# A change to a kernel

A Trainium2 kernel in raw Bass. Each change is traced through the code before it is run; then its result is given, and at the end why.

## The inputs

From the reference program:

~~~python
D_MODEL = 1024
BATCH = 1
SEQ = 512
DEPTH = 1
DEC_BATCH = 1
DEC_SEQ = 32
PAST_LEN = 256
CHUNK = 64
EPS = 1e-6
MLA_HEADS = 8
Q_LORA = 256
KV_LORA = 128
NOPE_DIM = 64
ROPE_DIM = 32
V_DIM = 64
ROPE_THETA = 10000.0
QBLK = 128
GLA_HEADS = 4
GLA_DK = 128
GLA_DV = 256
GATE_RANK = 16
GATE_TEMP = 16.0
GLA_BLOCK = 16
N_GROUPS = 4
EXPERTS_PER_GROUP = 8
N_EXPERTS = 32
TOP_K = 2
EXPERT_FF = 512
ROUTE_BLOCK = 128
IN_SPLITS = (Q_LORA, KV_LORA, ROPE_DIM, GLA_HEADS * GLA_DK, GLA_HEADS * GLA_DK, GLA_HEADS * GLA_DV, GATE_RANK, GLA_HEADS * GLA_DV, D_MODEL, D_MODEL)
IN_COLS = Q_LORA + KV_LORA + ROPE_DIM + 2 * GLA_HEADS * GLA_DK + 2 * GLA_HEADS * GLA_DV + GATE_RANK + 2 * D_MODEL
kernel_name = "streaming_mla_gla_hier_moe"
~~~

The reference program's inputs, by name, type and shape:

~~~text
x_prompt: float32 [1, 512, 1024]
x_sample: float32 [1, 32, 1024]
cache_ckv: float32 [1, 1, 256, 128]
cache_krope: float32 [1, 1, 256, 32]
state_gla: float32 [1, 1, 4, 128, 256]
w_in: float32 [1, 1024, 5552]
g_norm_mix: float32 [1, 1024]
g_qnorm: float32 [1, 256]
w_uq: float32 [1, 256, 768]
g_kvnorm: float32 [1, 128]
w_ukv: float32 [1, 128, 1024]
w_gate2: float32 [1, 16, 512]
b_gate2: float32 [1, 512]
g_gla_norm: float32 [1, 256]
w_branch_a: float32 [1, 512, 1024]
w_branch_b: float32 [1, 1024, 1024]
w_out: float32 [1, 1024, 1024]
g_norm_ffn: float32 [1, 1024]
w_router_group: float32 [1, 1024, 4]
b_router_group: float32 [1, 4]
w_router_expert: float32 [1, 1024, 32]
b_router_expert: float32 [1, 32]
w_exp_gate: float32 [1, 32, 1024, 512]
w_exp_up: float32 [1, 32, 1024, 512]
w_exp_down: float32 [1, 32, 512, 1024]
g_norm_final: float32 [1024]
~~~

## The kernel

This version passes the check below. Parts that the changes do not touch are left out, as marked.

~~~python
from contextlib import ExitStack
import numpy as np
import concourse.bass as bass
from concourse import mybir
ALU = mybir.AluOpType
ACT = mybir.ActivationFunctionType
AX = mybir.AxisListType
F32 = mybir.dt.float32
F32R = mybir.dt.float32r
BF16 = mybir.dt.bfloat16
U32 = mybir.dt.uint32
I32 = mybir.dt.int32
P = 128
D = 1024
SEQ, DEC, PAST = 512, 32, 256
TOK = SEQ + DEC
HALF = TOK // 2
NT = 5
ROWS = [P, P, P, P, DEC]
KD = D // P
EPS = 1e-6
HEADS, Q_LORA, KV_LORA, NOPE, ROPE, VD = 8, 256, 128, 64, 32, 64
QK = NOPE + ROPE
# ... lines 24 to 29 stand in the diff
NOVER = (2 * TOK) // (SLOTS + 1)
# ... lines 31 to 38 stand in the diff
COLS = {}
_c = 0
# ... lines 41 to 52 left out
def shape_constants():
    c = np.zeros((P, NCONST), np.float32)
    def put(name, a):
        at, n = CONST_AT[name]
# ... lines 57 to 62 left out
    half = ROPE // 2
# ... lines 64 to 66 left out
    rope = np.zeros((P, TOK), np.float32)
# ... lines 68 to 111 left out
NRAW, NHIGH, NSPLIT = 3, 3, 2
# ... lines 113 to 115 left out
def outputs():
    o = []
    for n, (k, j) in enumerate(WT):
# ... lines 119 to 121 left out
        if (k, j) == ("uq", 1):
            o += [("V", b, None) for b in range(7)] + [("K", hp, None) for hp in range(2)]
            for u in range(len(UNITS)):
                if u in KEYS_AT:
                    o.append(("K", KEYS_AT[u], None))
                part = fill_part(u)
# ... lines 128 to 152 left out
        self.eng, self.sem, self.n = eng, sem, 0
# ... lines 154 to 158 left out
def hT_high(nc, act, i, hTf_ready, hT_hi, hT_f, hT_hi_ready):
    act.wait_ge(hTf_ready, i + 1)
    nc.scalar.copy(hT_hi[:, :, i * P:i * P + ROWS[i]], hT_f[i][:, :, 0:ROWS[i]]).then_inc(hT_hi_ready, 1)
def run_pairs(eng, pair):
    pair(0, 0)
# ... lines 164 to 169 stand in the diff
    tok = slice(i * P, i * P + ROWS[i])
    engine.tensor_tensor(hT_lo[:, :, tok], hT_f[i][:, :, 0:ROWS[i]], hT_hi[:, :, tok].bitcast(F32),
# ... lines 172 to 176 left out
def _build(nc, t, ctx):
    def sem(name):
        return ctx.enter_context(nc.semaphore(name))
    def flat(name):
        return t[name].rearrange("a b c -> (a b) c")
    BASE = 16512
    class Region:
        def __init__(self, at):
            self.at = at
        def __call__(self, name, shape, dt=F32, after=None):
            n = 1
            for s in shape[1:]:
                n *= s
            size = n * mybir.dt.size(dt)
            h = nc.alloc_sbuf_tensor_at(name, shape, dt, offset=self.at)
            self.at += (size + 31) // 32 * 32
            return h
    R = Region(BASE)
    X = R("x_rows", [P, NT, D])
# ... lines 196 to 209 left out
    g_fin = R("g_fin", [P, D])
# ... lines 211 to 213 left out
    st_x = R("st_x", [P, 6, NT])
    meta = R("meta", [1, NOVER + 1], I32)
    G1 = R("gather_at", [P, NBLK])
    S1 = R("scatter_at", [P, NBLK])
# ... lines 218 to 223 stand in the diff
    wlo = [R(f"wlo{n}", [P, D], F32R) for n in range(NSPLIT)]
    HT = R.at
    hT_hi = R("hT_hi", [P, KD, TOK], F32R)
    hT_lo = R("hT_lo", [P, KD, TOK], F32R)
    ARENA = R.at
    LAST = 229344
    A = Region(ARENA)
# ... lines 231 to 284 left out
    S_smp = nc.alloc_sbuf_tensor_at("S_smp", [P, GH, DV], F32, offset=LAST - 4096)
# ... lines 286 to 312 left out
    K_ = Region(RING)
    xsb = K_("xsb", [P, D])
    xsT = K_("xsT", [P, KD, P])
    hg = K_("hg", [P, 2, FF])
    hT2 = K_("hT2", [P, 2, 4, SLOTS])
    yo = K_("yo", [P, 2, FF])
    W_ = Region(K_.at)
    parts = [W_(f"we{n}", [P, 4096]) for n in range(3 * NSETS)]
    we = [parts[1:4], parts[4:7], [parts[0], parts[7], parts[8]]]
    PART = 16384
    assert K_.at + PART >= HT and K_.at + 6 * PART <= YT and K_.at + 7 * PART <= MG and W_.at >= F_.at
    RT = W_.at
# ... lines 325 to 330 left out
    q_i = M_("q_i", [P, 2 * NT, NBLK], BF16)
    q_c = M_("q_c", [P, NT, NBLK], BF16)
# ... lines 333 to 341 stand in the diff
        at, n = CONST_AT[name]
        return cst[0:rows, at:at + n]
    proj = ctx.enter_context(nc.psum_tensor("proj", [P, 2, 2, 512], F32))
    bank = ctx.enter_context(nc.psum_tensor("bank", [P, 4, 512], F32))
    rows = nc.dram_tensor("token_rows", (TOK, D), F32, kind="Internal").ap()
    ys = nc.dram_tensor("expert_out", (4 * TOK, FF), F32, kind="Internal").ap()
# ... lines 348 to 350 left out
    w_eu = t["w_exp_up"].rearrange("a e (p k) f -> (a e) p (k f)", p=P)
# ... lines 352 to 358 stand in the diff
    we_loaded = [[sem(f"we_loaded{s}_{n}") for n in range(3)] for s in range(NSETS)]
    up_done = sem("up_done")
    silu_done = sem("silu_done")
    act_done = [sem(f"act_done{s}") for s in range(2)]
    hT2_done = sem("hT2_done")
# ... lines 364 to 370 stand in the diff
    xT_ready = sem("xT_ready")
# ... lines 372 to 443 left out
    xsb_set = sem("xsb_set")
    dispatched = sem("dispatched")
    all_stored = sem("all_stored")
    more_idx = sem("more_idx")
    meta_ready = sem("meta_ready")
    xs_loaded = sem("xs_loaded")
    xsT_done = sem("xsT_done")
    xsT_copied = sem("xsT_copied")
    more_x = sem("more_x")
    more_w = sem("more_w")
    more_xT = sem("more_xT")
    more_xT_copied = sem("more_xT_copied")
    more_up = sem("more_up")
# ... lines 457 to 460 left out
    more_down = sem("more_down")
# ... lines 462 to 464 left out
    comb_done = sem("comb_done")
    comb_rms = sem("comb_rms")
    comb_inv = sem("comb_inv")
    y_scaled = sem("y_scaled")
    y_ready = sem("y_ready")
    y_last = sem("y_last")
# ... lines 471 to 477 stand in the diff
    consts_set = sem("consts_set")
    act_seq, dve_seq = sem("act_seq"), sem("dve_seq")
    def chunk_views(L, c):
        ns = L // SUB
        n0 = GH * ns * L
        n1 = GH * L
        def part(at, n):
# ... lines 485 to 491 left out
    T_ = Region(RT)
# ... lines 493 to 498 left out
    rT = T_("rT", [P, NT, NE])[:, :, :]
    O1 = T_("O1", [P, NT, NE])[:, :, :]
    O2 = T_("O2", [P, NT, NE])[:, :, :]
# ... lines 502 to 505 left out
    cum = [T_(f"cum{n}", [P, NE])[:, :] for n in range(2)]
    nb = T_("nb", [P, NE])[:, :]
    nb8 = T_("nb8", [P, NE, 8])[:, :, :]
# ... lines 509 to 514 stand in the diff
    @block.sync
    def _(sp):
        def weight_source(n):
            kind, j = WT[n]
            dst = raw[n % NRAW]
            if kind == "kr":
                d3 = dst[:, :].rearrange("p (k c) -> p k c", k=KD)
                src = w_in.rearrange("(k p) c -> p k c", p=P)
# ... lines 523 to 525 left out
            if kind == "uq":
                d4 = dst[:, :].rearrange("p (k h c) -> p k h c", k=2, h=4)
                src = w_uq.rearrange("(k p) (h c) -> p k h c", p=P, c=QK)
# ... lines 529 to 537 left out
        def load_weights(n):
            if n >= NRAW:
                sp.wait_ge(w_split, n - NRAW + 1)
# ... lines 541 to 547 stand in the diff
                sp.dma_start(g_q[:, :], t["g_q_cols"]).then_inc(const_loaded, 16)
# ... lines 549 to 554 left out
        for part in range(2):
            sp.dma_start(w_kv[:, part * FF:(part + 1) * FF].rearrange("p (h c) -> p h c", c=NOPE),
                         w_ukv.rearrange("p (h t c) -> p t h c", t=2, c=NOPE)[:, part]).then_inc(kv_loaded, 16)
# ... lines 558 to 561 left out
        sp.dma_start(b_rt[:, 0:GROUPS], t["b_router_group"].to_broadcast([P, GROUPS])).then_inc(sides_loaded, 16)
        sp.dma_start(b_rt[:, GROUPS:], t["b_router_expert"].to_broadcast([P, NE])).then_inc(sides_loaded, 16)
        sp.dma_start(w_rt[:, :, 0:GROUPS], flat("w_router_group").rearrange("(k p) c -> p k c", p=P)).then_inc(sides_loaded, 16)
        sp.dma_start(w_rt[:, :, GROUPS:GROUPS + NE], flat("w_router_expert").rearrange("(k p) c -> p k c", p=P)).then_inc(sides_loaded, 16)
        for n in range(NRAW, len(WT)):
            load_weights(n)
            if n == WT_INDEX["gr", EARLY_GR]:
                sp.wait_ge(out_copied, 1)
                sp.dma_start(t["ckv_prompt"].rearrange("a b (c p) d -> p (a b c) d", p=P), obuf[:, 0:4, :]).then_inc(lat_stored, 16)
# ... lines 571 to 577 stand in the diff
                sp.dma_start(t["gla_prompt"].rearrange("a b h p v -> p (a b h) v"), S_st[:, :, :]).then_inc(S_stored, 16)
                sp.wait_ge(S_ready, 5)
                sp.dma_start(t["gla_sample"].rearrange("a b h p v -> p (a b h) v"), S_smp[:, :, :]).then_inc(S_stored, 16)
            if 0 <= n - WT_INDEX["ga", 6] < NT:
# ... lines 582 to 597 stand in the diff
            sp.wait_ge(h2_ready, i + 1)
            sp.dma_start(rows[i * P:i * P + ROWS[i], :], h2[0:ROWS[i], i, :]).then_inc(rows_stored, 16)
# ... lines 600 to 604 left out
        def next_weights(it, u):
            s = u % NSETS
            sp.wait_ge(up_done, it * (2 * NSETS) + u + 1)
            load_expert(s, 0, it * (2 * NSETS) + u + NSETS)
            load_expert(s, 1, it * (2 * NSETS) + u + NSETS)
            sp.wait_ge(down_done, it * (2 * NSETS) + u + 1)
            load_expert(s, 2, it * (2 * NSETS) + u + NSETS)
        full, rest = divmod(NE - NSETS, 2 * NSETS)
# ... lines 613 to 621 stand in the diff
            with sp.Fori(0, NOVER) as b:
                with sp.If(b < n_more):
                    e = sp.value_load(meta[0:1, bass.ds(b, 1)], min_val=0, max_val=NE - 1)
# ... lines 625 to 643 stand in the diff
    @block.gpsimd
    def _(pool):
# ... lines 646 to 672 left out
                low_output(h)
# ... lines 674 to 681 stand in the diff
            pool.indirect_dma_start(out=ys[:, :], out_offset=bass.IndirectOffsetOnAxis(ap=sidx[s][:, 0:1], axis=0),
                                    in_=yo[:, s, :], in_offset=None, bounds_check=4 * TOK - 1, oob_is_err=False)\
                .then_inc(done, 16)
        pool.sem_inc(more_free, 1)
        pool.wait_ge(blk_ready, 1)
        for c in range(2):
            nc.gpsimd.tensor_tensor(q_i[:, c * NT:(c + 1) * NT, :], is_blk[:, c * NT:(c + 1) * NT, :],
                                    con("tok_i").unsqueeze(2).to_broadcast([P, NT, NBLK]), ALU.mult)
        nc.gpsimd.tensor_tensor(q_c[:, :, :], is_blk[:, NT:, :], con("valid").unsqueeze(2).to_broadcast([P, NT, NBLK]),
# ... lines 691 to 728 stand in the diff
        emitted = [0]
# ... lines 730 to 789 left out
        for half in range(2):
# ... lines 791 to 795 left out
        for half in range(2):
# ... lines 797 to 894 left out
        for c in range(NT):
            L = ROWS[c]
# ... lines 897 to 903 left out
        def decays(c):
            L = ROWS[c]
# ... lines 906 to 932 left out
        for c in range(NT):
            L = ROWS[c]
# ... lines 935 to 999 left out
        for j in range(EARLY_A, 8):
# ... lines 1001 to 1007 stand in the diff
            for half in range(2):
                mm = pe.matmul(bank[0:64, 2 + half, 0:HALF], w_rt[:, j, :], yT[:, j, half * HALF:(half + 1) * HALF],
                               start=(j == 0), stop=(j == KD - 1))
# ... lines 1011 to 1045 left out
        at = bank[:, 3, 0:NBLK]
# ... lines 1047 to 1050 left out
            mm = pe.matmul(bank[:, 2, 0:NBLK], lanes[:, NT + i, :], q_c[:, i, :], start=(i == 0), stop=(i == NT - 1))
        mm.then_inc(maps_done, 1)
# ... lines 1053 to 1061 stand in the diff
                               start=(k == 0), stop=(k == KD - 1))
            mm.then_inc(done, 1)
        def turn_hidden(s, done):
            hidden = hg[0:SLOTS, s, :].rearrange("l (p k) -> l k p", k=4)
# ... lines 1066 to 1073 stand in the diff
            mm.then_inc(done, 1)
# ... lines 1075 to 1083 stand in the diff
                for part in range(2):
                    pe.wait_ge(we_loaded[u % NSETS][part], it * 32 + 16 * (u // NSETS) + 16)
                up(s, slice(s * SLOTS, (s + 1) * SLOTS), w[0], w[1], up_done)
            for s in range(2):
                u = 2 * m + s
                pe.wait_ge(consts_set, 1)
                pe.wait_ge(act_done[s], it * NSETS + m + 1)
                turn_hidden(s, hT2_done)
                pe.wait_ge(hT2_copied[s], it * NSETS + m + 1)
# ... lines 1093 to 1116 stand in the diff
        need = [0] * NRAW
        def high(n):
# ... lines 1119 to 1121 left out
            nc.scalar.copy(whi[n % NHIGH][:, 0:c], raw[n % NRAW][:, 0:c]).then_inc(w_high, 1)
# ... lines 1123 to 1131 left out
        def root_mean_square(junk, src, out, done):
            step(nc.scalar.activation(junk, src, ACT.Square, accum_out=out))
            step.settle()
            nc.scalar.activation(out, out, ACT.Sqrt, scale=1.0 / D, bias=eps_col[0:out.shape[0], :]).then_inc(done, 1)
# ... lines 1136 to 1142 stand in the diff
        for i in range(NT):
            hT_high(nc, act, i, hTf_ready, hT_hi, hT_f, hT_hi_ready)
# ... lines 1145 to 1148 left out
        def output_gate(j):
            o, ps = out_of("gr", j)
            nc.scalar.activation(halves(grs[:, j, :]), ps, ACT.Silu).then_inc(proj_read[o % 2], 1)
# ... lines 1152 to 1176 left out
        def keys(hp):
# ... lines 1178 to 1182 left out
            for a in range(2):
                last = nc.scalar.copy(kcat[hp % 2][0:NOPE, a, :].rearrange("p (c k) -> p c k", c=2),
# ... lines 1185 to 1236 left out
        for c in range(NT):
            L = ROWS[c]
# ... lines 1239 to 1246 left out
        def copy_decays(c):
            L = ROWS[c]
# ... lines 1249 to 1254 left out
        def exponentials(c):
            L = ROWS[c]
# ... lines 1257 to 1280 left out
        for c in range(NT):
            L = ROWS[c]
# ... lines 1283 to 1353 left out
        nc.scalar.activation(st_x[:, 1, :], st_x[:, 1, :], ACT.Sqrt, scale=1.0 / D, bias=eps_col[:, :]).then_inc(x2_rms, 1)
        act.wait_ge(x2_inv, 1)
        for i in range(NT):
            r = ROWS[i]
            act.wait_ge(x2_ready, i + 1)
            nc.scalar.mul(h2[0:r, i, :], X[0:r, i, :], st_x[0:r, 4, i:i + 1]).then_inc(h2_ready, 1)
# ... lines 1360 to 1363 left out
        def pair(it, m):
            for s in range(2):
# ... lines 1366 to 1388 stand in the diff
        step = Steps(dve, dve_seq)
# ... lines 1390 to 1407 left out
        v.memset(w_rt[:, :, GROUPS + NE:], 0.0)
# ... lines 1409 to 1414 stand in the diff
            dve.wait_ge(x_rms, i + 1)
            inverse(st_x[0:r, 3, i:i + 1], st_x[0:r, 0, i:i + 1])
            v.tensor_scalar(xn[i % 2][0:r, :], X[0:r, i, :], st_x[0:r, 3, i:i + 1], None, ALU.mult).then_inc(xn_ready, 1)
# ... lines 1418 to 1420 left out
        for i in range(NT):
            r = ROWS[i]
            dve.wait_ge(xT_ready, i + 1)
            for b in range(2):
                src = bank[:, 2 * (i % 2) + b, :].rearrange("p (k c) -> p k c", k=4)[:, :, 0:r]
                last = v.tensor_tensor(hT_f[i][:, 4 * b:4 * b + 4, 0:r], src,
                                       g_mix[:, 4 * b:4 * b + 4].unsqueeze(2).to_broadcast([P, 4, r]), ALU.mult)
            last.then_inc(hTf_ready, 1)
# ... lines 1429 to 1443 left out
        for dst, c0, n in ((0, 0, SEQ), (SEQ + PAST, SEQ, DEC)):
            last = v.scalar_tensor_tensor(ckvA[:, dst:dst + n], kvr[:, c0:c0 + n], g_kv[:, 0:1], rk[:, c0:c0 + n],
# ... lines 1446 to 1451 left out
            step(v.tensor_tensor(rtmp[64:96, 0, :], src[64:96], con("rope")[64:96], ALU.mult))
            step(v.tensor_tensor(rtmp[64:96, 1, :], src[96:128], con("rope")[96:128], ALU.mult))
# ... lines 1454 to 1508 left out
        for c in range(NT):
            L = ROWS[c]
# ... lines 1511 to 1516 left out
        def exponents(c):
            L = ROWS[c]
# ... lines 1519 to 1534 left out
        def decayed(c):
            L = ROWS[c]
# ... lines 1537 to 1580 left out
        for c in range(NT):
            L = ROWS[c]
# ... lines 1583 to 1644 left out
        def bc(ap, n):
            return ap.unsqueeze(2).to_broadcast([P, NT, n])
        def row(name, n):
            return con(name).unsqueeze(1).to_broadcast([P, NT, n])
        def run(ins):
            step(ins)
            step.settle()
# ... lines 1652 to 1702 left out
        for c, O in enumerate((O1, O2)):
# ... lines 1704 to 1729 left out
        def gather_numbers(q, done):
            for s in range(2):
                cols = bass.ds(q * 2 + s, 1) if not isinstance(q, int) else slice(2 * q + s, 2 * q + s + 1)
                lane = slice(s * SLOTS, (s + 1) * SLOTS)
                last = v.tensor_scalar(gidx[lane, :], G1[lane, cols], 1.0, None, ALU.mult)
            last.then_inc(done, 1)
        gather_numbers(0, gidx_ready)
# ... lines 1737 to 1742 stand in the diff
            v.tensor_copy(hT2[:, s, :, :], bank[:, 2 + s, 0:4 * SLOTS].rearrange("p (k l) -> p k l", k=4)).then_inc(done, 1)
        def turned_rows(done):
            for b in range(2):
                last = v.tensor_tensor(xsT[:, 4 * b:4 * b + 4, :], bank[:, b, :].rearrange("p (k l) -> p k l", k=4),
                                       g_rows[:, 4 * b:4 * b + 4].unsqueeze(2).to_broadcast([P, 4, P]), ALU.mult)
            last.then_inc(done, 1)
        def pair(it, m):
            dve.wait_ge(xsT_done, it * NSETS + m + 1)
            turned_rows(xsT_copied)
            gather_numbers(it * NSETS + m + 1, gidx_ready)
            for s in range(2):
                dve.wait_ge(silu_done, it * (2 * NSETS) + 2 * m + s + 1)
                gated(s, act_done[s])
            for s in range(2):
                e = it * (2 * NSETS) + 2 * m + s
                dve.wait_ge(hT2_done, e + 1)
                hidden_copy(s, hT2_copied[s])
                dve.wait_ge(down_done, e + 1)
                if m:
                    dve.wait_ge(ys_stored[s], it * (16 * NSETS) + 16 * m)
                v.tensor_copy(yo[:, s, :], proj[:, s, 1, :])
# ... lines 1764 to 1775 stand in the diff
                    v.tensor_scalar(sidx[0][:, :], S1[:, bass.ds(b + NE, 1)], 1.0, None, ALU.mult)
                    v.tensor_scalar(gidx[0:SLOTS, :], G1[0:SLOTS, bass.ds(b + NE, 1)], 1.0, None, ALU.mult).then_inc(more_idx, 1)
# ... lines 1778 to 1780 left out
                    gated(0, more_act)
                    dve.wait_ge(more_hT, b + 1)
# ... lines 1783 to 1806 stand in the diff
OUTS = [("y_prompt", (1, SEQ, D)), ("y_sample", (1, DEC, D)), ("ckv_prompt", (1, 1, SEQ, KV_LORA)),
        ("krope_prompt", (1, 1, SEQ, ROPE)), ("gla_prompt", (1, 1, GH, DK, DV)), ("ckv_sample", (1, 1, DEC, KV_LORA)),
        ("krope_sample", (1, 1, DEC, ROPE)), ("gla_sample", (1, 1, GH, DK, DV))]
def kernel(**inputs):
# ... lines 1811 to 1813 left out
    arrays = {n: np.ascontiguousarray(inputs[n]) for n in INS}
    arrays["shape_constants"] = shape_constants()
# ... lines 1816 to 1821 stand in the diff
        t[n] = nc.dram_tensor(f"out_{n}", shape, F32, kind="ExternalOutput").ap()
# ... lines 1823 to 1825 left out
~~~

## The check

Each version is built for the chip and then run in the instruction-level simulator with its race detector on. The run must end, and the outputs must be finite and agree with the reference within bounds. A version can fail by a data race, a semaphore race, a deadlock, NaN or inf, wrong values, a read of memory that it has not written, or a refusal by the build. The simulator fills memory that was never written with NaN and refuses most reads of bytes that still belong to an earlier tile.

## Change 1, to the kernel above

~~~diff
--- before.py
+++ after.py
@@ -24,6 +24,7 @@
 ATT_SCALE = float(1.0 / np.sqrt(QK))
 GH, DK, DV, RANK = 4, 128, 256, 16
 SUB = 32
+POOL_FINAL = 3
 GROUPS, PER_GROUP, NE, FF = 4, 8, 32, 512
 SLOTS = 64
 NMAIN = NE * SLOTS
@@ -31,8 +32,9 @@
 NBLK = NE + NOVER
 PAIRS = NE // 2
 NSETS = 3
-ROUNDS = (PAIRS - 1) // NSETS
-assert ROUNDS * NSETS + 1 == PAIRS
+ROUNDS = (PAIRS - 2) // NSETS
+LATE_PAIRS = PAIRS - 2 - ROUNDS * NSETS
+SPARE = (NE - 3) % NSETS
 KEYS = SEQ + PAST + DEC
 BIG = 1e30
 EXP_CAP = 80.0
@@ -164,6 +166,8 @@
     with eng.Fori(0, ROUNDS) as it:
         for m in range(1, NSETS + 1):
             pair(it, m)
+    for m in range(1, LATE_PAIRS + 1):
+        pair(ROUNDS, m)
 DVE_LOW = (1, 3)
 def hT_low(engine, eng, i, hT_hi_ready, hT_hi, hT_lo, hT_f, hT_ready):
     eng.wait_ge(hT_hi_ready, i + 1)
@@ -218,6 +222,7 @@
     gidx = R("gidx", [P, 1], U32)
     sidx = [R(f"sidx{n}", [P, 1], U32) for n in range(2)]
     gate = R("gate", [P, 2, NT])
+    last_gates = R("last_gates", [P, NT, 2])
     RING = R.at
     raw = [R(f"raw{n}", [P, D]) for n in range(NRAW)]
     whi = [R(f"whi{n}", [P, D], F32R) for n in range(NHIGH)]
@@ -333,9 +338,9 @@
     lanes = M_("lanes", [P, 2 * NT, P], BF16)
     vacant = M_("vacant", [P, NBLK])
     assert M_.at <= K_.at
-    Z_ = Region(K_.at + PART)
-    zc = [Z_(f"zc{n}", [P, 2, D]) for n in range(NT)]
-    zo = [Z_(f"zo{n}", [P, D]) for n in range(NT)]
+    zc_at = (W_.at - 9 * PART, W_.at - 9 * PART + PART // 2, W_.at - 2 * PART, W_.at - 3 * PART // 2, W_.at - PART)
+    zc = [nc.alloc_sbuf_tensor_at(f"zc{n}", [P, 2, D], F32, offset=at) for n, at in enumerate(zc_at)]
+    assert [parts.index(p) for p in we[SPARE]] == [0, 7, 8]
     def gate_home(n, j):
         return sg1 if n else sg0 if j < EARLY_A else sg2
     def con(name, rows=P):
@@ -352,7 +357,7 @@
     w_ed = t["w_exp_down"].rearrange("a e (p k) f -> (a e) p (k f)", p=P)
     def x_src(i):
         return flat("x_prompt")[i * P:(i + 1) * P, :] if i < 4 else flat("x_sample")
-    x_loaded = [sem(f"x_loaded{i}") for i in range(NT)]
+    rows_loaded = [sem(f"rows_loaded{i}") for i in range(NT)]
     w_loaded = [sem(f"w_loaded{n}") for n in range(NRAW)]
     proj_read = [sem(f"proj_read{n}") for n in range(2)]
     y_stored = sem("y_stored")
@@ -364,7 +369,15 @@
     hT2_copied = [sem(f"hT2_copied{s}") for s in range(2)]
     down_done = sem("down_done")
     yo_ready = sem("yo_ready")
-    combined_loaded = [sem(f"combined_loaded{n}") for n in range(NT)]
+    ys_zeroed = sem("ys_zeroed")
+    last_gates_ready = sem("last_gates_ready")
+    gate_rows_done = sem("gate_rows_done")
+    picks_ready = sem("picks_ready")
+    half_loaded = [sem(f"half_loaded{n}") for n in range(3)]
+    last_y = sem("last_y")
+    picked = sem("picked")
+    second_scaled = sem("second_scaled")
+    second_added = sem("second_added")
     ys_stored = [sem(f"ys_stored{s}") for s in range(2)]
     x_rms = sem("x_rms")
     xn_ready = sem("xn_ready")
@@ -471,7 +484,7 @@
     lat_stored = sem("lat_stored")
     const_loaded = sem("const_loaded")
     sides_loaded = sem("sides_loaded")
-    g_fin_loaded = sem("g_fin_loaded")
+    late_loaded = sem("late_loaded")
     kv_loaded = sem("kv_loaded")
     caches_loaded = sem("caches_loaded")
     state_loaded = sem("state_loaded")
@@ -509,6 +522,13 @@
     nbe = T_("nbe", [1, NOVER, NE])[:, :, :]
     bef = T_("bef", [1, NOVER])[:, :]
     assert T_.at <= LAST, T_.at
+    U_ = Region(RT)
+    pick = [U_(f"pick{s}", [P, TOK]) for s in range(2)]
+    xsb2 = U_("xsb2", [P, D])
+    assert U_.at <= T_.at
+    numbers = con("rope")
+    def pick_out(i):
+        return (bank[:, 0:2, :], proj[:, 0, :, :], bank[:, 2:4, :], proj[:, 1, :, :])[i % 4]
     def x2_source(i):
         return bank[:, 0:2, :] if i in (0, 3) else proj[:, OUT_INDEX["x2", i] % 2, :, :]
     block = ctx.enter_context(nc.Block())
@@ -541,7 +561,7 @@
             for dst, src in weight_source(n):
                 sp.dma_start(dst, src).then_inc(w_loaded[n % NRAW], 16)
         for i in range(NT):
-            sp.dma_start(X[0:ROWS[i], i, :], x_src(i)).then_inc(x_loaded[i], 16)
+            sp.dma_start(X[0:ROWS[i], i, :], x_src(i)).then_inc(rows_loaded[i], 16)
             if i == 0:
                 sp.dma_start(cst[:, :], t["shape_constants"]).then_inc(const_loaded, 16)
                 sp.dma_start(g_mix[:, :], t["g_mix_cols"]).then_inc(const_loaded, 16)
@@ -571,7 +591,11 @@
                 sp.dma_start(t["ckv_sample"].rearrange("a b p d -> (a b p) d"), obuf[0:DEC, 4, :]).then_inc(lat_stored, 16)
                 sp.dma_start(t["krope_prompt"].rearrange("a b (c p) d -> p (a b c) d", p=P), kbuf[:, 0:4, :]).then_inc(lat_stored, 16)
                 sp.dma_start(t["krope_sample"].rearrange("a b p d -> (a b p) d"), kbuf[0:DEC, 4, :]).then_inc(lat_stored, 16)
+                zeros = S_smp[:, 0:2, :].rearrange("p a b -> p (a b)").unsqueeze(1).to_broadcast([P, 4 * TOK // P, FF])
+                sp.wait_ge(consts_set, 1)
+                sp.dma_start(ys.rearrange("(n p) d -> p n d", p=P), zeros).then_inc(ys_zeroed, 16)
             if n == WT_INDEX["gv", 5]:
+                sp.wait_ge(ys_zeroed, 16)
                 sp.dma_start(S_smp[:, :, :], t["state_gla"].rearrange("a b h p v -> p (a b h) v")).then_inc(state_loaded, 16)
             if n == WT_INDEX["ga", 5]:
                 sp.wait_ge(S_ready, 4)
@@ -582,16 +606,17 @@
                 i = n - WT_INDEX["ga", 6]
                 sp.wait_ge(ob_ready, GH)
                 sp.wait_ge(mg_ready, 1)
-                sp.dma_start(X[0:ROWS[i], i, :], x_src(i)).then_inc(x_loaded[i], 16)
-        def load_expert(s, part, e):
+                sp.dma_start(X[0:ROWS[i], i, :], x_src(i)).then_inc(rows_loaded[i], 16)
+        def load_expert(s, part, e, cols=slice(0, 4096), done=None):
             w = (w_eg, w_eu, w_ed)[part]
             src = w[e:e + 1] if isinstance(e, int) else w[bass.ds(e, 1)]
-            sp.dma_start(we[s][part][:, :], src.rearrange("o p n -> (o p) n")).then_inc(we_loaded[s][part], 16)
+            sp.dma_start(we[s][part][:, cols], src.rearrange("o p n -> (o p) n")[:, cols]).then_inc(done or we_loaded[s][part], 16)
         sp.wait_ge(proj_done, OUT_INDEX["wb", 7] + 1)
         sp.wait_ge(mg_ready, 8)
         for s, part in ((0, 0), (0, 1), (0, 2), (1, 0), (1, 1)):
             load_expert(s, part, s)
-        sp.dma_start(g_fin[:, :], t["g_norm_final"].rearrange("(a d) -> a d", a=1).to_broadcast([P, D])).then_inc(g_fin_loaded, 16)
+        sp.dma_start(g_fin[:, :], t["g_norm_final"].rearrange("(a d) -> a d", a=1).to_broadcast([P, D])).then_inc(late_loaded, 16)
+        sp.dma_start(numbers, t["token_numbers"].to_broadcast([P, TOK])).then_inc(late_loaded, 16)
         sp.wait_ge(proj_done, OUT_INDEX["wo", 7] + 1)
         load_expert(2, 0, 2)
         for i in range(NT):
@@ -613,9 +638,17 @@
         with sp.Fori(0, full) as it:
             for u in range(2 * NSETS):
                 next_weights(it, u)
-        for u in range(rest):
+        for u in range(rest - 1):
             next_weights(full, u)
-        sp.wait_ge(down_done, NE)
+        sp.wait_ge(up_done, NE - 3)
+        for part in range(2):
+            load_expert((NE - 1) % NSETS, part, NE - 1, slice(0, 2048))
+        for part in range(2):
+            load_expert((NE - 1) % NSETS, part, NE - 1, slice(2048, 4096), half_loaded[part])
+        sp.wait_ge(down_done, NE - 3)
+        load_expert((NE - 1) % NSETS, 2, NE - 1, slice(0, 2048))
+        load_expert((NE - 1) % NSETS, 2, NE - 1, slice(2048, 4096), half_loaded[2])
+        sp.wait_ge(down_done, NE - 2)
         sp.wait_ge(meta_ready, 1)
         n_more = sp.value_load(meta[0:1, NOVER:NOVER + 1], min_val=0, max_val=NOVER)
         with sp.If(n_more > 0):
@@ -625,19 +658,19 @@
                     sp.wait_ge(more_free, b + 1)
                     for part in range(3):
                         w = (w_eg, w_eu, w_ed)[part]
-                        sp.dma_start(we[0][part][:, :], w[bass.ds(e, 1)].rearrange("o p n -> (o p) n")).then_inc(more_w, 16)
+                        sp.dma_start(we[SPARE][part][:, :], w[bass.ds(e, 1)].rearrange("o p n -> (o p) n")).then_inc(more_w, 16)
         sp.wait_ge(all_stored, 1)
         pair_rows = ys.rearrange("(t x) d -> t (x d)", x=4)
         for i in range(NT):
             sp.dma_start(zc[i][0:ROWS[i], :, :].rearrange("p c d -> p (c d)"), pair_rows[i * P:i * P + ROWS[i], :])\
-                .then_inc(combined_loaded[i], 16)
+                .then_inc(rows_loaded[i], 16)
         for i in range(NT):
-            if i < NT - 1:
+            if i < POOL_FINAL:
                 sp.wait_ge(y_ready, i + 1)
             else:
-                sp.wait_ge(y_last, 1)
+                sp.wait_ge(y_last, i - POOL_FINAL + 1)
             dst = flat("y_prompt")[i * P:(i + 1) * P, :] if i < 4 else flat("y_sample")
-            sp.dma_start(dst, zo[i][0:ROWS[i], :]).then_inc(y_stored, 16)
+            sp.dma_start(dst, zc[i][0:ROWS[i], 0, :]).then_inc(y_stored, 16)
         sp.wait_ge(y_stored, 16 * NT)
         sp.wait_ge(S_stored, 32)
         sp.wait_ge(lat_stored, 64)
@@ -674,8 +707,8 @@
         pool.wait_ge(w_split, len(WT))
         nc.gpsimd.memset(xsb[:, :], 0.0).then_inc(xsb_set, 1)
         pool.wait_ge(xsb_set, 1)
-        def gather(n, done):
-            pool.indirect_dma_start(out=xsb[0:n, :], out_offset=None, in_=rows[:, :],
+        def gather(dst, n, done):
+            pool.indirect_dma_start(out=dst[0:n, :], out_offset=None, in_=rows[:, :],
                                     in_offset=bass.IndirectOffsetOnAxis(ap=gidx[0:n, 0:1], axis=0),
                                     bounds_check=TOK - 1, oob_is_err=False).then_inc(done, 16)
         def scatter(s, done):
@@ -691,38 +724,45 @@
                                 ALU.mult).then_inc(onehots_i_ready, 1)
         pool.wait_ge(rows_stored, 16 * NT)
         pool.wait_ge(gidx_ready, 1)
-        gather(P, xs_loaded)
+        gather(xsb, P, xs_loaded)
+        pool.wait_ge(ys_zeroed, 16)
         def pair(it, m):
             pool.wait_ge(gidx_ready, it * NSETS + m + 2)
             pool.sem_inc(dispatched, 1)
-            gather(P, xs_loaded)
+            gather(xsb, P, xs_loaded)
             for s in range(2):
                 pool.wait_ge(yo_ready, it * (2 * NSETS) + 2 * m + s + 1)
                 pool.sem_inc(dispatched, 1)
                 scatter(s, ys_stored[s])
         run_pairs(pool, pair)
-        pool.wait_ge(xs_loaded, 16 * (PAIRS + 1))
         pool.wait_ge(meta_ready, 1)
         n_more = pool.value_load(meta[0:1, NOVER:NOVER + 1], min_val=0, max_val=NOVER)
         with pool.If(n_more > 0):
+            pool.wait_ge(picks_ready, 1)
+            nc.gpsimd.memset(xsb2[:, :], 0.0).then_inc(xsb_set, 1)
+            pool.wait_ge(xsb_set, 2)
             with pool.Fori(0, NOVER) as b:
                 with pool.If(b < n_more):
                     pool.wait_ge(more_idx, b + 1)
                     pool.sem_inc(dispatched, 1)
-                    gather(SLOTS, more_x)
+                    gather(xsb2, SLOTS, more_x)
                     pool.wait_ge(more_yo, b + 1)
                     pool.sem_inc(dispatched, 1)
                     scatter(0, more_stored)
                     pool.wait_ge(more_stored, b * 16 + 16)
                     pool.sem_inc(more_free, 1)
         for s in range(2):
-            pool.wait_ge(ys_stored[s], 16 * PAIRS)
+            pool.wait_ge(ys_stored[s], 16 * (PAIRS - 1))
         pool.sem_inc(all_stored, 1)
-        pool.wait_ge(g_fin_loaded, 16)
-        for i in range(NT - 1):
+        pool.wait_ge(late_loaded, 32)
+        for i in range(NT):
+            r = ROWS[i]
+            pool.wait_ge(second_scaled, i + 1)
+            nc.gpsimd.tensor_tensor(X[0:r, i, :], zc[i][0:r, 1, :], X[0:r, i, :], ALU.add).then_inc(second_added, 1)
+        for i in range(POOL_FINAL):
             r = ROWS[i]
             pool.wait_ge(y_scaled, i + 1)
-            nc.gpsimd.tensor_tensor(zo[i][0:r, :], zo[i][0:r, :], g_fin[0:r, :], ALU.mult).then_inc(y_ready, 1)
+            nc.gpsimd.tensor_tensor(zc[i][0:r, 0, :], zc[i][0:r, 0, :], g_fin[0:r, :], ALU.mult).then_inc(y_ready, 1)
     @block.tensor
     def _(pe):
         ident = con("ident")
@@ -1001,7 +1041,7 @@
             for kind in ("ga", "wa", "gb", "wb"):
                 product(kind, j)
         for i in range(NT):
-            pe.wait_ge(x_loaded[i], 32)
+            pe.wait_ge(rows_loaded[i], 32)
         pe.wait_ge(w_rt_ready, 1)
         def logits(j):
             pe.wait_ge(x2T_read, j + 1)
@@ -1053,9 +1093,20 @@
         pe.wait_ge(proj_read[0], len([o for o in range(len(OUT)) if o % 2 == 0]))
         pe.wait_ge(proj_read[1], len([o for o in range(len(OUT)) if o % 2 == 1]))
         pe.wait_ge(gidx_ready, 1)
-        xs_rows = xsb[:, :].rearrange("l (p k) -> l k p", k=KD)
-        def up(s, cols, wg, wu, done):
+        pe.wait_ge(last_gates_ready, 1)
+        for s in range(2):
+            row = proj[:, s, :, :].rearrange("p a b -> p (a b)")
+            for i in range(NT):
+                r = ROWS[i]
+                mm = pe.matmul(row[:, i * P:i * P + r], last_gates[0:r, i, s:s + 1].to_broadcast([r, P]), ident[0:r, 0:r],
+                               start=True, stop=True)
+            mm.then_inc(gate_rows_done, 1)
+        def turned(rows_):
+            return rows_[:, :].rearrange("l (p k) -> l k p", k=KD)
+        def up(s, cols, wg, wu, done, half=None):
             for k in range(KD):
+                if half and k in (0, KD // 2):
+                    half(k)
                 pe.matmul(proj[0:SLOTS, s, 0, :], xsT[:, k, cols], wg[:, k * FF:(k + 1) * FF],
                           start=(k == 0), stop=(k == KD - 1))
                 mm = pe.matmul(proj[64:64 + SLOTS, s, 0, :], xsT[:, k, cols], wu[:, k * FF:(k + 1) * FF],
@@ -1066,8 +1117,10 @@
             for k in range(4):
                 mm = pe.transpose(bank[:, 2 + s, k * SLOTS:(k + 1) * SLOTS], hidden[:, k, :], ident[0:SLOTS, 0:SLOTS])
             mm.then_inc(done, 1)
-        def down(s, wd, done):
+        def down(s, wd, done, half=None):
             for k in range(4):
+                if half and k in (0, 2):
+                    half(k)
                 pe.matmul(proj[0:SLOTS, s, 1, :], hT2[:, s, k, :], wd[:, k * D:k * D + FF], start=(k == 0), stop=(k == 3))
                 mm = pe.matmul(proj[64:64 + SLOTS, s, 1, :], hT2[:, s, k, :], wd[:, k * D + FF:(k + 1) * D],
                                start=(k == 0), stop=(k == 3))
@@ -1075,9 +1128,11 @@
         def pair(it, m):
             pe.wait_ge(xs_loaded, it * (16 * NSETS) + 16 * m + 16)
             for k in range(KD):
-                mm = pe.transpose(bank[:, k // 4, (k % 4) * P:(k % 4 + 1) * P], xs_rows[:, k, :], ident)
+                mm = pe.transpose(bank[:, k // 4, (k % 4) * P:(k % 4 + 1) * P], turned(xsb)[:, k, :], ident)
             mm.then_inc(xsT_done, 1)
             pe.wait_ge(xsT_copied, it * NSETS + m + 1)
+            if isinstance(it, int) and it == m == 0:
+                pe.wait_ge(picks_ready, 1)
             for s in range(2):
                 u = 2 * m + s
                 w = we[u % NSETS]
@@ -1093,24 +1148,77 @@
                 pe.wait_ge(we_loaded[u % NSETS][2], it * 32 + 16 * (u // NSETS) + 16)
                 down(s, we[u % NSETS][2], down_done)
         run_pairs(pe, pair)
-        pe.wait_ge(yo_ready, NE)
         pe.wait_ge(meta_ready, 1)
         n_more = pe.value_load(meta[0:1, NOVER:NOVER + 1], min_val=0, max_val=NOVER)
         with pe.If(n_more > 0):
+            pe.wait_ge(yo_ready, NE - 2)
             with pe.Fori(0, NOVER) as b:
                 with pe.If(b < n_more):
                     pe.wait_ge(more_x, b * 16 + 16)
                     for k in range(KD):
-                        mm = pe.transpose(bank[:, k // 4, (k % 4) * P:(k % 4 + 1) * P], xs_rows[:, k, :], ident)
+                        mm = pe.transpose(bank[:, k // 4, (k % 4) * P:(k % 4 + 1) * P], turned(xsb2)[:, k, :], ident)
                     mm.then_inc(more_xT, 1)
                     pe.wait_ge(more_xT_copied, b + 1)
                     pe.wait_ge(more_w, b * 48 + 48)
-                    up(0, slice(0, SLOTS), we[0][0], we[0][1], more_up)
+                    up(0, slice(0, SLOTS), we[SPARE][0], we[SPARE][1], more_up)
                     pe.wait_ge(consts_set, 1)
                     pe.wait_ge(more_act, b + 1)
                     turn_hidden(0, more_hT)
                     pe.wait_ge(more_hT_copied, b + 1)
-                    down(0, we[0][2], more_down)
+                    down(0, we[SPARE][2], more_down)
+        pe.wait_ge(xs_loaded, 16 * PAIRS)
+        for k in range(KD):
+            mm = pe.transpose(bank[:, k // 4, (k % 4) * P:(k % 4 + 1) * P], turned(xsb)[:, k, :], ident)
+        mm.then_inc(xsT_done, 1)
+        pe.wait_ge(xsT_copied, PAIRS)
+        loads = 16 * ((NE - 2) // NSETS + 1)
+        assert (NE - 2) // NSETS == (NE - 1) // NSETS
+        w0, w1 = we[(NE - 2) % NSETS], we[(NE - 1) % NSETS]
+        n0, n1 = we_loaded[(NE - 2) % NSETS], we_loaded[(NE - 1) % NSETS]
+        def last_rows(s, i, start, stop):
+            r = ROWS[i]
+            out = pick_out(i)
+            for half in range(2):
+                rows_ = slice(64 * half, 64 * half + 64)
+                mm = pe.matmul(out[0:r, half, :], pick[s][rows_, i * P:i * P + r], yo[rows_, s, :], start=start, stop=stop)
+            if stop:
+                mm.then_inc(picked, 1)
+        def up_half(k):
+            for part in range(2):
+                if k:
+                    pe.wait_ge(half_loaded[part], 16)
+                else:
+                    pe.wait_ge(n1[part], loads)
+        def down_half(k):
+            if k:
+                pe.wait_ge(half_loaded[2], 16)
+            else:
+                pe.wait_ge(n1[2], loads)
+        for part in range(2):
+            pe.wait_ge(n0[part], loads)
+        up(0, slice(0, SLOTS), w0[0], w0[1], up_done)
+        pe.wait_ge(act_done[0], PAIRS)
+        turn_hidden(0, hT2_done)
+        pe.wait_ge(hT2_copied[0], PAIRS)
+        pe.wait_ge(n0[2], loads)
+        down(0, w0[2], down_done)
+        up(1, slice(SLOTS, P), w1[0], w1[1], up_done, up_half)
+        pe.wait_ge(last_y, 1)
+        last_rows(0, 0, True, False)
+        last_rows(0, 1, True, False)
+        pe.wait_ge(act_done[1], PAIRS)
+        turn_hidden(1, hT2_done)
+        pe.wait_ge(hT2_copied[1], PAIRS)
+        down(1, w1[2], down_done, down_half)
+        last_rows(0, 2, True, False)
+        pe.wait_ge(last_y, 2)
+        for i in range(3):
+            last_rows(1, i, False, True)
+        last_rows(0, 3, True, False)
+        last_rows(1, 3, False, True)
+        pe.wait_ge(comb_done, 1)
+        last_rows(0, 4, True, False)
+        last_rows(1, 4, False, True)
     @block.scalar
     def _(act):
         step = Steps(act, act_seq)
@@ -1136,7 +1244,7 @@
         act.wait_ge(consts_set, 1)
         def x_root(i):
             r = ROWS[i]
-            act.wait_ge(x_loaded[i], 16)
+            act.wait_ge(rows_loaded[i], 16)
             root_mean_square(squares[0:r, :], X[0:r, i, :], st_x[0:r, 0, i:i + 1], x_rms)
         for i in range(3):
             x_root(i)
@@ -1366,23 +1474,43 @@
                 act.wait_ge(up_done, it * (2 * NSETS) + 2 * m + s + 1)
                 nc.scalar.activation(hg[0:SLOTS, s, :], proj[0:SLOTS, s, 0, :], ACT.Silu).then_inc(silu_done, 1)
         run_pairs(act, pair)
-        act.wait_ge(hT2_done, NE)
         act.wait_ge(meta_ready, 1)
         n_more = act.value_load(meta[0:1, NOVER:NOVER + 1], min_val=0, max_val=NOVER)
         with act.If(n_more > 0):
+            act.wait_ge(hT2_done, NE - 2)
             with act.Fori(0, NOVER) as b:
                 with act.If(b < n_more):
                     act.wait_ge(more_up, b + 1)
                     nc.scalar.activation(hg[0:SLOTS, 0, :], proj[0:SLOTS, 0, 0, :], ACT.Silu).then_inc(more_silu, 1)
+        act.wait_ge(up_done, NE - 1)
+        nc.scalar.activation(hg[0:SLOTS, 0, :], proj[0:SLOTS, 0, 0, :], ACT.Silu).then_inc(silu_done, 1)
+        act.wait_ge(hT2_done, NE - 1)
+        nc.scalar.copy(hT2[:, 0, :, :], bank[:, 2, 0:4 * SLOTS].rearrange("p (k l) -> p k l", k=4)).then_inc(hT2_copied[0], 1)
+        act.wait_ge(all_stored, 1)
+        act.wait_ge(down_done, NE - 1)
+        nc.scalar.copy(yo[:, 0, :], proj[:, 0, 1, :]).then_inc(last_y, 1)
+        act.wait_ge(up_done, NE)
+        nc.scalar.activation(hg[0:SLOTS, 1, :], proj[0:SLOTS, 1, 0, :], ACT.Silu).then_inc(silu_done, 1)
+        act.wait_ge(hT2_done, NE)
+        nc.scalar.copy(hT2[:, 1, :, :], bank[:, 3, 0:4 * SLOTS].rearrange("p (k l) -> p k l", k=4)).then_inc(hT2_copied[1], 1)
+        def second_scale(i):
+            r = ROWS[i]
+            act.wait_ge(rows_loaded[i], 48)
+            nc.scalar.mul(zc[i][0:r, 1, :], zc[i][0:r, 1, :], gate[0:r, 1, i:i + 1]).then_inc(second_scaled, 1)
+        second_scale(0)
+        act.wait_ge(down_done, NE)
+        nc.scalar.copy(yo[:, 1, :], proj[:, 1, 1, :]).then_inc(last_y, 1)
+        for i in range(1, NT):
+            second_scale(i)
         def last_scale(i):
             r = ROWS[i]
             act.wait_ge(comb_inv, i + 1)
-            nc.scalar.mul(zo[i][0:r, :], X[0:r, i, :], st_x[0:r, 5, i:i + 1]).then_inc(y_scaled, 1)
+            nc.scalar.mul(zc[i][0:r, 0, :], X[0:r, i, :], st_x[0:r, 5, i:i + 1]).then_inc(y_scaled, 1)
         for i in range(NT):
             r = ROWS[i]
             act.wait_ge(comb_done, i + 1)
-            root_mean_square(zo[i][0:r, :], X[0:r, i, :], st_x[0:r, 2, i:i + 1], comb_rms)
-            if i:
+            root_mean_square(zc[i][0:r, 1, :], X[0:r, i, :], st_x[0:r, 2, i:i + 1], comb_rms)
+            if 0 < i <= POOL_FINAL:
                 last_scale(i - 1)
     @block.vector
     def _(dve):
@@ -1409,6 +1537,7 @@
         v.memset(st_x[:, 1, :], 1.0)
         v.memset(caches[:, 1, :, 0:64], 0.0)
         v.memset(caches[:, 1, :, 96:P], 0.0)
+        v.memset(S_smp[:, 0:2, :], 0.0)
         v.memset(glr[0:RANK + 1, :], 1.0).then_inc(consts_set, 1)
         def normed(i):
             r = ROWS[i]
@@ -1737,6 +1866,15 @@
         run(v.scalar_tensor_tensor(S1[:, :], choice, 2.0, vacant[:, :], ALU.mult, ALU.add))
         run(v.scalar_tensor_tensor(S1[:, :], token, 4.0, S1[:, :], ALU.mult, ALU.add))
         run(v.tensor_scalar(S1[:, :], S1[:, :], con("half"), None, ALU.add))
+        for c, O in enumerate((O1, O2)):
+            run(v.tensor_tensor(rT[:, :, 2 * c:2 * c + 2], O[:, :, NE - 2:NE], bc(gate[:, c, :], 2), ALU.mult))
+        v.tensor_tensor(last_gates[:, :, :], rT[:, :, 0:2], rT[:, :, 2:4], ALU.add).then_inc(last_gates_ready, 1)
+        dve.wait_ge(late_loaded, 32)
+        for s in range(2):
+            dve.wait_ge(gate_rows_done, s + 1)
+            row_ = proj[:, s, :, :].rearrange("p a b -> p (a b)")[:, 0:TOK]
+            last = v.scalar_tensor_tensor(pick[s][:, :], numbers, G1[:, NE - 2 + s:NE - 1 + s], row_, ALU.is_equal, ALU.mult)
+        last.then_inc(picks_ready, 1)
         def gated(s, done):
             v.tensor_tensor(hg[0:SLOTS, s, :], hg[0:SLOTS, s, :], proj[64:64 + SLOTS, s, 0, :], ALU.mult).then_inc(done, 1)
         def hidden_copy(s, done):
@@ -1764,12 +1902,12 @@
                 cols = bass.ds(e, 1) if not isinstance(e, int) else slice(e, e + 1)
                 v.tensor_scalar(sidx[s][:, :], S1[:, cols], 1.0, None, ALU.mult).then_inc(yo_ready, 1)
         run_pairs(dve, pair)
-        for s in range(2):
-            dve.wait_ge(ys_stored[s], 16 * PAIRS)
-        dve.wait_ge(xs_loaded, 16 * (PAIRS + 1))
         dve.wait_ge(meta_ready, 1)
         n_more = dve.value_load(meta[0:1, NOVER:NOVER + 1], min_val=0, max_val=NOVER)
         with dve.If(n_more > 0):
+            for s in range(2):
+                dve.wait_ge(ys_stored[s], 16 * (PAIRS - 1))
+            dve.wait_ge(xs_loaded, 16 * PAIRS)
             with dve.Fori(0, NOVER) as b:
                 with dve.If(b < n_more):
                     dve.wait_ge(more_free, b + 1)
@@ -1783,24 +1921,42 @@
                     hidden_copy(0, more_hT_copied)
                     dve.wait_ge(more_down, b + 1)
                     v.tensor_copy(yo[:, 0, :], proj[:, 0, 1, :]).then_inc(more_yo, 1)
-        def combine(i):
+        dve.wait_ge(xsT_done, PAIRS)
+        turned_rows(xsT_copied)
+        for s in range(2):
+            dve.wait_ge(silu_done, NE - 1 + s)
+            gated(s, act_done[s])
+        def add_first(i):
             r = ROWS[i]
-            xi = X[0:r, i, :]
-            dve.wait_ge(combined_loaded[i], 16)
-            step(v.scalar_tensor_tensor(xi, zc[i][0:r, 0, :], gate[0:r, 0, i:i + 1], xi, ALU.mult, ALU.add))
+            dve.wait_ge(second_added, i + 1)
+            step(v.scalar_tensor_tensor(X[0:r, i, :], zc[i][0:r, 0, :], gate[0:r, 0, i:i + 1], X[0:r, i, :], ALU.mult, ALU.add))
+        def add_last(i):
+            r = ROWS[i]
+            dve.wait_ge(picked, i + 1)
             step.settle()
-            v.scalar_tensor_tensor(xi, zc[i][0:r, 1, :], gate[0:r, 1, i:i + 1], xi, ALU.mult, ALU.add).then_inc(comb_done, 1)
-        combine(0)
+            xi = X[0:r, i, :].rearrange("p (a b) -> p a b", a=2)
+            v.tensor_tensor(xi, xi, pick_out(i)[0:r], ALU.add).then_inc(comb_done, 1)
+        def root_inverse(i):
+            r = ROWS[i]
+            dve.wait_ge(comb_rms, i + 1)
+            v.reciprocal(st_x[0:r, 5, i:i + 1], st_x[0:r, 2, i:i + 1]).then_inc(comb_inv, 1)
+        def final(i):
+            r = ROWS[i]
+            dve.wait_ge(comb_inv, i + 1)
+            dve.wait_ge(late_loaded, 32)
+            v.scalar_tensor_tensor(zc[i][0:r, 0, :], X[0:r, i, :], st_x[0:r, 5, i:i + 1], g_fin[0:r, :], ALU.mult, ALU.mult)\
+                .then_inc(y_last, 1)
+        add_first(0)
+        add_first(1)
         for i in range(NT):
-            if i + 1 < NT:
-                combine(i + 1)
-            dve.wait_ge(comb_rms, i + 1)
-            v.reciprocal(st_x[0:ROWS[i], 5, i:i + 1], st_x[0:ROWS[i], 2, i:i + 1]).then_inc(comb_inv, 1)
-        i, r = NT - 1, ROWS[NT - 1]
-        dve.wait_ge(comb_inv, NT)
-        dve.wait_ge(g_fin_loaded, 16)
-        v.scalar_tensor_tensor(zo[i][0:r, :], X[0:r, i, :], st_x[0:r, 5, i:i + 1], g_fin[0:r, :], ALU.mult, ALU.mult)\
-            .then_inc(y_last, 1)
+            add_last(i)
+            if i + 2 < NT:
+                add_first(i + 2)
+            if i:
+                root_inverse(i - 1)
+        final(3)
+        root_inverse(4)
+        final(4)
 INS = ["x_prompt", "x_sample", "cache_ckv", "cache_krope", "state_gla", "w_in", "w_uq", "w_ukv", "w_gate2", "b_gate2",
        "w_branch_a", "w_branch_b", "w_out", "w_router_group", "b_router_group", "w_router_expert",
        "b_router_expert", "w_exp_gate", "w_exp_up", "w_exp_down", "g_norm_final"]
@@ -1816,6 +1972,7 @@
     for n, src in (("g_mix_cols", "g_norm_mix"), ("g_q_cols", "g_qnorm"), ("g_kv_cols", "g_kvnorm"), ("g_gla_cols", "g_gla_norm"),
                    ("g_ffn_cols", "g_norm_ffn")):
         arrays[n] = np.ascontiguousarray(np.asarray(inputs[src]).reshape(-1, P).T)
+    arrays["token_numbers"] = np.arange(TOK, dtype=np.float32).reshape(1, -1)
     arrays["g_ffn_rows"] = np.ascontiguousarray(np.asarray(inputs["g_norm_ffn"]).reshape(P, -1))
     t = {n: nc.dram_tensor(f"in_{n}", a.shape, mybir.dt.from_np(a.dtype), kind="ExternalInput").ap() for n, a in arrays.items()}
     for n, shape in OUTS:
~~~

### Trace

1. The hunks in order.
- Constants: `ROUNDS=(16-2)//3=4`, `LATE_PAIRS=2`, `SPARE=29%3=2`, `POOL_FINAL=3`.
- `run_pairs`: two static pairs after the loop.
- SBUF: `last_gates` added, `zc` moved to expert parts 0, 7 and 8, `zo` dropped, `pick`/`xsb2` laid over `T_`, `numbers` laid over the rope constant.
- Semaphores: `x_loaded` and `combined_loaded` become `rows_loaded`; `g_fin_loaded` becomes `late_loaded`; several are new.
- sync: zeroes `ys`, splits expert 31's load in halves, uses `we[SPARE]` for overflow, stores from `zc`.
- gpsimd: `gather` takes a destination, 15 scatters per side, second-choice add.
- tensor: gate rows into `proj`, last pair peeled, `last_rows` into `pick_out`.
- scalar, vector: peeled last pair, new combine.
- `kernel`: `token_numbers`.

2. Does the pair count close? `pair(0,0)`, then 4×3, then `pair(4,1)`, `pair(4,2)`: indices 0, 1..12, 13, 14. Experts 0..29 run there; 30 and 31 are peeled. Gathers: one before the pairs plus 15 gives 256 on `xs_loaded`, equal to `16 * PAIRS`. Vector's `pair(4,2)` calls `gather_numbers(15)`, the sixteenth `gidx_ready`; gpsimd waits 4·3+2+2=16. Closed.

3. Do the weight loads close? `divmod(29,6)=(4,5)`; the loop covers experts 3..26, `range(rest - 1)` gives 27..30. Expert 31 uses set 1, last used by 28. `up_done >= 29` and `down_done >= 29` cover 28. Sets 0 and 1 each reach 11 counted loads (0,3..30 and 1,4..31): `loads = 16*(30//3+1) = 176`. Expert 31's second halves count on their own `half_loaded`. `up` reads columns from `k*512`, so k=4 starts at 2048; `down` reads from `k*1024`, so k=2 starts at 2048. Both `half(k)` calls sit there. The overflow loads go into set 2 after `down_done >= 30`, past expert 29. Closed.

4. Does the moved `zc` hit live weights? Each is 2·1024·4=8192 bytes, half of PART. Offsets W_.at−9·PART, −8.5·PART, −2·PART, −1.5·PART and −PART are parts 0, 0, 7, 7, 8: exactly `we[2]`, as the assertion says. The loads wait `all_stored`, which follows both `ys_stored` at 240 and the overflow block; expert 29 and overflow have been read by then. Experts 30 and 31 live in sets 0 and 1. Closed.

5. Is `ys` zeroed properly? 4·544=2176=17·128 rows, so the view is [128,17,512]; the source is 512 floats of `S_smp` repeated. The memset precedes the `consts_set` increment on the same Vector engine, and sync waits for it. gpsimd waits `ys_zeroed` before its scatters, and the state load into `S_smp` waits it too. Whether another early buffer lies over `S_smp`, or `("gv", 5)` precedes `("gr", EARLY_GR)` in WT, depends on left-out lines; nothing printed shows either.

6. Is the gate row right? `last_gates` sums O1·gate0 and O2·gate1 on columns 30 and 31. The matmul of the broadcast column against `ident[0:r,0:r]` gives gate(token n) on every partition. Offsets 0..511 stay in one bank, tile 4 is 512..543 in the next; each matmul keeps the one-bank rule that the Trainium skill's PSUM page states. These writes follow all `proj_read` waits. Vector waits `gate_rows_done`, and tensor waits `picks_ready` before the first `up` into `proj`. Vector's read of slot 0 and tensor's write of slot 1 are different banks.

7. Is `numbers` live, and is the match exact? `rope` has TOK columns; sync overwrites it after `mg_ready` 8 and the last `wb` product, and the printed rope reads are in Vector's earlier work. `late_loaded >= 32` covers both DMAs. `G1` converts directly to the gather index, with the half offset added only to `S1`, so it is a token number or a vacant value. `scalar_tensor_tensor` has one PSUM tensor input, which is legal.

8. Does `pick`/`xsb2` destroy routing scratch? `pick` is written after Vector's last printed `T_` use, `rT` into `last_gates`. The `xsb2` memset waits `picks_ready`. The size is 2176·2+4096=8448 bytes, held by `assert U_.at <= T_.at`; the complete `T_` sum cannot be formed. `last_gates` adds 64 padded bytes below.

9. Peeled pair. `xsT` is rewritten after `xsT_done` 16, which tensor raises after `up` of 29 and any overflow; the PSUM and TensorE pages of the Trainium skill say matmuls complete in program order. `down(0)` into `proj[:,0,1]` could overtake Vector's copy of expert 28's output? `act_done[0] >= 16` comes from Vector's `gated(0)` after that copy. Scalar rewrites `hg[:,1]` after `up_done` 32, behind tensor's earlier turn. Its copies wait `hT2_done` 31 and 32, after the previous `down`. `yo` is overwritten by scalar only after `all_stored`, so no scatter is still reading it. `hT2_copied` gets 15 from Vector and the sixteenth from Scalar, in forced order.

10. `pick_out` banks. Tile 0 uses bank 0-1, freed by `xsT_copied` 16. Tile 1 uses `proj[:,0]`, freed by `act_done[0]` and `last_y` 1. Tile 2 uses bank 2-3, freed by both `hT2_copied` 16 waits. Tile 3 uses `proj[:,1]`, freed by `act_done[1]` and `last_y` 2. Tile 4 reuses bank 0-1 after `comb_done` 1. Each bank starts with `start=True` for expert 30 and adds expert 31. Do two row tiles meet in one bank? Half 0 always takes rows 0..63 and the first bank, half 1 rows 64..127 and the second. Closed among the writes of `last_rows`. Increments of `picked` are in order 0..4.

11. Combine and cycles. `rows_loaded` reaches 16, 32, 48; scalar scales `zc[i][:,1]` after 48. gpsimd adds it into X, raises `second_added`, Vector adds the first choice, settles, adds PSUM. The square junk goes to `zc[i][:,1]`, already read. `last_scale` covers tiles 0..2 for gpsimd; Vector's `final` covers 3 and 4. Vector's `root_inverse(3)` needs `comb_rms` 4, scalar's tile 3, which precedes `last_scale(2)`; `comb_inv` 3 comes at Vector's i=3. `picked` 5 needs only `comb_done` 1. `y_last` reaches 1 and 2 as sync waits. `all_stored` needs nothing from the peeled pair, so scalar's wait on it makes no cycle.

12. Overflow path. gpsimd gathers 64 rows into `xsb2`, zeroed on all 128 partitions before tensor transposes it, so `xsb` keeps pair 15's rows. Vector waits `xs_loaded` 256 and both `ys_stored` 240 before rewriting `gidx` and `sidx`. Tensor waits `yo_ready` 30 before reusing `proj[:,0]`.

13. No fault follows from the printed lines. The riskiest new access is the early use of `S_smp` as the zero source, ordered by `consts_set` and `ys_zeroed`; its early neighbours are left out. Of the fully visible accesses, the riskiest is tile 4's reuse of bank 0-1, closed by `pe.wait_ge(comb_done, 1)`. The forecast is a pass.

Verdict before the run: it passes the check (chance of passing: 80 in 100).

### Result

The version passed the check.

## Why change 1 passed

A near version was refused by the build:

~~~text
ValueError: I-1031: Engine Pool is invalid for TensorScalarPtr instruction. Must be DVE. A scalar_tensor_tensor runs only on the Vector engine (DVE), and the compiler refuses the program. Use nc.vector.scalar_tensor_tensor
  line 1968, in kernel: build(nc, t)
  line 180, in build: _build(nc, t, ctx)
  line 677, in _build: @block.gpsimd
  line 761, in _: nc.gpsimd.scalar_tensor_tensor(X[0:r, i, :], zc[i][0:r, 1, :], gate[0:r, 1, i:i + 1], X[0:r, i, :],
~~~

From that version to this one (the hunks that bear on the fault; 10 others are left out):

~~~diff
--- before.py
+++ after.py
@@ -370,12 +370,12 @@
     down_done = sem("down_done")
     yo_ready = sem("yo_ready")
-    combined_loaded = [sem(f"combined_loaded{n}") for n in range(NT)]
     ys_zeroed = sem("ys_zeroed")
-    numbers_loaded = sem("numbers_loaded")
     last_gates_ready = sem("last_gates_ready")
     gate_rows_done = sem("gate_rows_done")
     picks_ready = sem("picks_ready")
+    half_loaded = [sem(f"half_loaded{n}") for n in range(3)]
     last_y = sem("last_y")
     picked = sem("picked")
+    second_scaled = sem("second_scaled")
     second_added = sem("second_added")
     ys_stored = [sem(f"ys_stored{s}") for s in range(2)]
@@ -664,5 +664,5 @@
         for i in range(NT):
             sp.dma_start(zc[i][0:ROWS[i], :, :].rearrange("p c d -> p (c d)"), pair_rows[i * P:i * P + ROWS[i], :])\
-                .then_inc(combined_loaded[i], 16)
+                .then_inc(rows_loaded[i], 16)
         for i in range(NT):
             if i < POOL_FINAL:
@@ -755,10 +755,9 @@
             pool.wait_ge(ys_stored[s], 16 * (PAIRS - 1))
         pool.sem_inc(all_stored, 1)
-        pool.wait_ge(g_fin_loaded, 16)
+        pool.wait_ge(late_loaded, 32)
         for i in range(NT):
             r = ROWS[i]
-            pool.wait_ge(combined_loaded[i], 16)
-            nc.gpsimd.scalar_tensor_tensor(X[0:r, i, :], zc[i][0:r, 1, :], gate[0:r, 1, i:i + 1], X[0:r, i, :],
-                                           ALU.mult, ALU.add).then_inc(second_added, 1)
+            pool.wait_ge(second_scaled, i + 1)
+            nc.gpsimd.tensor_tensor(X[0:r, i, :], zc[i][0:r, 1, :], X[0:r, i, :], ALU.add).then_inc(second_added, 1)
         for i in range(POOL_FINAL):
             r = ROWS[i]
@@ -1489,6 +1494,13 @@
         act.wait_ge(hT2_done, NE)
         nc.scalar.copy(hT2[:, 1, :, :], bank[:, 3, 0:4 * SLOTS].rearrange("p (k l) -> p k l", k=4)).then_inc(hT2_copied[1], 1)
+        def second_scale(i):
+            r = ROWS[i]
+            act.wait_ge(rows_loaded[i], 48)
+            nc.scalar.mul(zc[i][0:r, 1, :], zc[i][0:r, 1, :], gate[0:r, 1, i:i + 1]).then_inc(second_scaled, 1)
+        second_scale(0)
         act.wait_ge(down_done, NE)
         nc.scalar.copy(yo[:, 1, :], proj[:, 1, 1, :]).then_inc(last_y, 1)
+        for i in range(1, NT):
+            second_scale(i)
         def last_scale(i):
             r = ROWS[i]
~~~

The weak place is the second-choice addition moved to Pool: the term needs a product with a per-token gate and a sum into `X`. The near version put both in one `nc.gpsimd.scalar_tensor_tensor(X[0:r, i, :], zc[i][0:r, 1, :], gate[0:r, 1, i:i + 1], X[0:r, i, :], ...)`, and the build refused exactly that call: "Engine Pool is invalid for TensorScalarPtr instruction. Must be DVE". The deciding rule comes from the message.

The passing version splits the work. Scalar waits `rows_loaded[i]` at 48 (16 for the first load, 32 for the reload, 48 for `zc`), multiplies `zc[i][0:r, 1, :]` in place by the gate and raises `second_scaled`. Pool waits `second_scaled` at `i + 1` and runs a plain `nc.gpsimd.tensor_tensor(..., ALU.add)`. Its operands `X` and `zc` lie in SBUF, so the skill's ban on Pool access to PSUM is kept; the skill's GPSIMD page gives an elementwise add there.

The remaining `scalar_tensor_tensor` calls printed are issued through `v`, on Vector. Vector's `add_first(i)` waits `second_added` before it rewrites `X`. The near run stopped at the build, so its synchronisation was not run.

On a chip. No chip run of this version is shown, and a pass in the simulator leaves that open.

The trace in hindsight. The forecast was right. Step 11 decided the replaced lines: it follows 48, `second_added` and the add into X. It never asked whether Pool may issue the instruction, which is what the near version failed on; step 7 asked only whether the PSUM input of a Vector call is legal. Steps 5, 7 and 8 leaned on left-out lines: the neighbours of `S_smp`, the making of `G1`, other reads of the rope constant and the `T_` total. The result settles the WT order doubt in step 5, since an early `("gv", 5)` would leave sync waiting on a DMA it had not issued, and it shows no early clash over `S_smp` in the simulated run.

To carry over. When a multiply-and-add with a per-partition scalar moves from Vector to Pool, check that Pool may issue that instruction at all: `scalar_tensor_tensor` runs only on Vector, while the float32 `tensor_tensor` add on SBUF operands here builds on Pool.
